# A change to a kernel

A Trainium2 kernel in Tile. Each change is traced through the code before it is run; then its result is given, and at the end why.

## The inputs

From the reference program:

~~~python
D_MODEL = 1024
BATCH = 1
SEQ = 512
DEPTH = 2
HEAD_DIM = 64
N_HEADS = D_MODEL // HEAD_DIM
SB_HEADS = N_HEADS // 2
NSA_HEADS = N_HEADS - SB_HEADS
NSA_KV_GROUPS = 2
FOX_HEADS = N_HEADS
CMP_LEN = 32
CMP_STRIDE = 16
SEL_LEN = 64
SEL_TOP = 16
WINDOW = 512
N_BRANCH = 3
Q_BLOCK = 128
ROPE_THETA = 500000.0
ROT_DIM = HEAD_DIM // 4
D_FF = 256 * ((8 * D_MODEL // 3 + 255) // 256)
CONV_WIDTH = 3
NORM_EPS = 1e-6
N_EVEN = (DEPTH + 1) // 2
N_ODD = DEPTH // 2
SB_W = SB_HEADS * HEAD_DIM
NSA_QW = NSA_HEADS * HEAD_DIM
NSA_KVW = NSA_KV_GROUPS * HEAD_DIM
EVEN_SPLITS = (SB_W, SB_W, SB_W, NSA_QW) + (NSA_KVW,) * 6 + (NSA_HEADS * N_BRANCH,)
EVEN_IN = sum(EVEN_SPLITS)
FOX_W = FOX_HEADS * HEAD_DIM
ODD_SPLITS = (FOX_W, FOX_W, FOX_W, FOX_HEADS)
ODD_IN = sum(ODD_SPLITS)
kernel_name = 'hybrid_stickbreak_nsa_fox_convffn'
_drawn_inputs = setup_inputs
def setup_inputs(seed: int = 0) -> dict:
    key = jax.random.key(seed)
    k = jax.random.split(key, 17)
    def nrm(kk, shape, scale):
        return jax.random.normal(kk, shape, jnp.float32) * scale
    d = D_MODEL
    lc = CMP_LEN * HEAD_DIM
    return {
        'x': nrm(k[0], (BATCH, SEQ, d), 1.0),
        'attn_norm': 1.0 + nrm(k[1], (DEPTH, d), 0.02),
        'ffn_norm': 1.0 + nrm(k[2], (DEPTH, d), 0.02),
        'ev_w_in': nrm(k[3], (N_EVEN, d, EVEN_IN), d ** -0.5),
        'ev_cmp_pos_k': nrm(k[4], (N_EVEN, CMP_LEN, HEAD_DIM), 0.2),
        'ev_cmp_pos_v': nrm(k[5], (N_EVEN, CMP_LEN, HEAD_DIM), 0.2),
        'ev_cmp_w_k': nrm(k[6], (N_EVEN, lc, HEAD_DIM), lc ** -0.5),
        'ev_cmp_w_v': nrm(k[7], (N_EVEN, lc, HEAD_DIM), lc ** -0.5),
        'ev_w_out': nrm(k[8], (N_EVEN, SB_W + NSA_QW, d), (SB_W + NSA_QW) ** -0.5),
        'od_w_in': nrm(k[9], (N_ODD, d, ODD_IN), d ** -0.5),
        'od_b_f': 2.0 + nrm(k[10], (N_ODD, FOX_HEADS), 0.5),
        'od_w_out': nrm(k[11], (N_ODD, FOX_W, d), FOX_W ** -0.5),
        'ffn_w_in': nrm(k[12], (DEPTH, d, 2 * D_FF), d ** -0.5),
        'ffn_conv_w': nrm(k[13], (DEPTH, CONV_WIDTH, D_FF), CONV_WIDTH ** -0.5),
        'ffn_conv_b': nrm(k[14], (DEPTH, D_FF), 0.02),
        'ffn_w_out': nrm(k[15], (DEPTH, D_FF, d), D_FF ** -0.5),
        'final_norm': 1.0 + nrm(k[16], (d,), 0.02),
    }
def setup_inputs(seed=0):
    import zlib
    import numpy as np
    out = dict(_drawn_inputs(seed))
    spreads = {}
    factors = {'attn_norm': 3.165,
     'ffn_norm': 2.782,
     'ev_cmp_pos_k': 8.0,
     'ffn_conv_b': 4.187,
     'final_norm': 2.864}
    for name, (base, spread) in spreads.items():
        noise = np.random.default_rng([zlib.crc32(name.encode()), seed]).standard_normal(out[name].shape)
        drawn = base * np.exp(spread * noise) if base else spread * noise
        out[name] = jnp.asarray(drawn.astype(out[name].dtype))
    for name, factor in factors.items():
        out[name] = (out[name] * factor).astype(out[name].dtype)
    return out
~~~

## The kernel

This version passes the check below. Parts that the changes do not touch are left out, as marked.

~~~python
from contextlib import ExitStack
import numpy as np
import concourse.bass as bass
import concourse.tile as tile
from concourse import mybir
from concourse._compat import with_exitstack
F32 = mybir.dt.float32
F32R = mybir.dt.float32r
BF = mybir.dt.bfloat16
AF = mybir.ActivationFunctionType
ALU = mybir.AluOpType
AX = mybir.AxisListType
PSUM = bass.MemoryType.PSUM
P = 128
SEQ = 512
D = 1024
NK = D // P
NF = 22
NB = SEQ // P
NEG = -1.0e30
EPS = 1e-6
POFF = ({0: 0, 1: 512, 3: 896, 2: 1024}, {2: 1280, 0: 1536, 1: 2048, 3: 2432})
TGRP = (((0, 0),), ((0, 1), (0, 3)), ((0, 2), (1, 2)), ((1, 0),), ((1, 1), (1, 3)))
EOFF = [0, 128, 384, 768]
NPERM = [0, 4, 1, 5, 2, 6, 3, 7]
class Fill:
    def __init__(self):
        self.q = []
    def add(self, *gens):
        self.q.extend([g, False] for g in gens)
    def _start(self, n):
        for it in self.q[:n]:
            if not it[1]:
                it[1] = True
                next(it[0])
    def step(self, n):
        while n > 0 and self.q:
            self._start(2)
            try:
                if next(self.q[0][0]) == "wait":
                    return
                n -= 1
            except StopIteration:
                self.q.pop(0)
    def all(self):
        while self.q:
            self.step(1)
    def get(self, d, key):
        while key not in d:
            self.step(1)
        return d[key]
def pipeline(pairs, fill, steps):
    p1 = p2 = None
    for n, h in enumerate(list(pairs) + [None, None]):
        seq = []
        if h is not None:
            seq.append(lambda: (h.S((3,)), h.S((2,))))
        if p2 is not None:
            seq.append(p2.V)
        if p1 is not None:
            seq.append(lambda: p1.T(0))
        if h is not None:
            seq.append(lambda: h.N(2))
        if p1 is not None:
            seq.append(lambda: p1.T(1))
        if h is not None:
            seq.append(lambda: h.S((0, 1)))
        if p1 is not None:
            seq.append(lambda: p1.T(2))
        if h is not None:
            seq.append(lambda: h.N(0))
        if p1 is not None:
            seq += [lambda: p1.T(3), lambda: p1.T(4)]
        f = steps(n)
        done = 0
        for m, a in enumerate(seq):
            a()
            want = f * (m + 1) // len(seq)
            fill.step(want - done)
            done = want
        p2, p1 = p1, h
@with_exitstack
def trunk(ctx, tc, A):
    nc = tc.nc
    pe, act, dve, pool, sp = nc.tensor, nc.scalar, nc.vector, nc.gpsimd, nc.sync
    EP = ctx.enter_context
    cp = EP(tc.tile_pool(name="cp", bufs=1))
    xp = EP(tc.tile_pool(name="xp", bufs=1))
    wp = EP(tc.tile_pool(name="wp", bufs=2))
    pp = EP(tc.tile_pool(name="pp", bufs=2, space=PSUM))
    def mm(out, l, r, st, sp_):
        pe.matmul(out, l, r, start=st, stop=sp_)
    def s_banks():
        return pp.tile([P, 2, SEQ], F32, tag="s", bufs=2, name="s")
    def s_bank():
        return s_banks()[:, 0]
    def table(last=None):
        if last is None:
            return act.preload_act_table_set("natural_log_exp_and_others").ins
        with tc.issue_after(last):
            return act.preload_act_table_set("natural_log_exp_and_others").ins
    table()
    silu = []
    X, XX = [], []
    def load_x():
        X.clear()
        XX.clear()
        for c in range(0, NK, 2):
            t = xp.tile([P, 2, SEQ], F32, tag=f"x{c // 2}", name=f"x{c // 2}")
            XX.append(t)
            for h in range(2):
                sp.dma_start(t[:, h], A["x"][c + h])
                X.append(t[:, h])
    def spare(n, shape, name, dt=F32):
        return xp.tile(shape, dt, tag=f"x{n}", name=name)
    XH = [xp.tile([P, SEQ], F32R, name=f"xh{c}") for c in range(NK)]
    XL = [xp.tile([P, SEQ], F32R, name=f"xl{c}") for c in range(NK)]
    ng = cp.tile([P, 5, NK], F32, name="ng")
    act.dma_start(ng, A["ng"])
    rstd = cp.tile([P, SEQ], F32, name="rstd")
    rtok = cp.tile([P, NB], F32, name="rtok")
    ident = cp.tile([P, P], F32, name="ident")
    maskb = cp.tile([P, 2, 2, P], BF, name="maskb")
    mk = cp.tile([P, SEQ], F32, name="mk")
    ones = cp.tile([P, P], F32, name="ones")
    conv = cp.tile([P, 2, NF, 4], F32, name="conv")
    mask32 = wp.tile([P, 2, 2, P], F32, tag="sq", bufs=2, name="mask32")
    def load_consts():
        for t, n in ((ones, "ones"), (ident, "ident"), (mask32, "mask2"), (mk, "mk"), (conv, "conv")):
            sp.dma_start(t, A[n])
        pool.tensor_copy(maskb, mask32)
    def weights(src, shape, alloc=None):
        w = wp.tile(shape, F32, tag="wraw", bufs=2, name="wraw")
        sp.dma_start(w, src)
        if alloc is not None:
            h, l = alloc(shape)
        else:
            h = wp.tile(shape, F32R, tag="whi", bufs=2, name="whi")
            l = wp.tile(shape, F32R, tag="wlo", bufs=2, name="wlo")
        act.copy(h, w)
        dve.tensor_sub(l, w, h.bitcast(F32))
        return h, l
    def unit(src, use):
        h, l = weights(src, [P, NK, P])
        yield
        ps = pp.tile([P, SEQ], F32, tag="mm", bufs=2, name="mm")
        for k in range(NK):
            mm(ps, h[:, k], XH[k], k == 0, False)
            mm(ps, l[:, k], XH[k], False, False)
            mm(ps, h[:, k], XL[k], False, k == NK - 1)
            if k == NK - 1:
                use(ps)
            yield
    def vgroup(srcs, n, use, allocs=(None, None)):
        ws = [weights(s, [P, NK // 2, n], a) for s, a in zip(srcs, allocs)]
        yield
        for tb in range(NB):
            t = slice(tb * P, tb * P + P)
            ps = pp.tile([P, SEQ], F32, tag="mm", bufs=2, name="mm")
            for k in range(NK):
                h, l = ws[k // 4]
                o = ps[:, 0:n]
                mm(o, XH[k][:, t], h[:, k % 4], k == 0, False)
                mm(o, XH[k][:, t], l[:, k % 4], False, False)
                mm(o, XL[k][:, t], h[:, k % 4], False, k == NK - 1)
                if k == NK - 1:
                    use(tb, ps)
                if k % 2 == 1:
                    yield
    ACC = [None]
    def squares(c, eng=pool):
        sq = wp.tile([P, SEQ], F32, tag="sq", bufs=2, name="sq")
        act.activation(sq, X[c], AF.Square)
        if c == 0:
            ACC[0] = cp.tile([P, SEQ], F32, tag="acc", name="acc")
            eng.tensor_copy(ACC[0], sq)
        else:
            eng.tensor_add(ACC[0], ACC[0], sq)
    def feed(c, layer):
        scale_x(c, layer)
        squares(c)
    def scale_x(c, layer):
        g = ng[:, layer, c:c + 1]
        act.activation(XH[c], X[c], AF.Copy, scale=g)
        dve.scalar_tensor_tensor(XL[c], X[c], g, XH[c].bitcast(F32), op0=ALU.mult, op1=ALU.subtract)
    def inv_sqrt(r, ss, n):
        t = wp.tile([P, SEQ], F32, tag="sq", bufs=2, name="rs_t")
        u = wp.tile([P, SEQ], F32, tag="sq", bufs=2, name="rs_u")
        t, u = t[:, :n], u[:, :n]
        dve.tensor_scalar(t, ss, 1.0 / D, EPS, op0=ALU.mult, op1=ALU.add)
        act.activation(u, t, AF.Ln)
        act.activation(r, u, AF.Exp, scale=-0.5)
        dve.tensor_mul(u, r, r)
        dve.scalar_tensor_tensor(u, t, -0.5, u, op0=ALU.mult, op1=ALU.mult)
        dve.scalar_tensor_tensor(r, u, 1.5, r, op0=ALU.add, op1=ALU.mult)
    def finish(srcs, oh, ol):
        n = len(oh)
        m = NK - 1
        ws = [weights(src, [P, kn, P]) for src, kn in srcs]
        hw = [(h[:, k], l[:, k]) for (h, l), (_, kn) in zip(ws, srcs) for k in range(kn)]
        pss = []
        for b in range(2):
            t = slice(256 * b, 256 * b + 256)
            ps = pp.tile([P, SEQ], F32, tag="mm", bufs=2, name="mm")
            pss.append(ps)
            for k in range(n):
                h, l = hw[k]
                mm(ps[:, 0:256], h, oh[k][:, t], k == 0, False)
                mm(ps[:, 0:256], l, oh[k][:, t], False, False)
                mm(ps[:, 0:256], h, ol[k][:, t], False, k == n - 1)
        for b in range(2):
            t = slice(256 * b, 256 * b + 256)
            dve.tensor_add(X[m][:, t], X[m][:, t], pss[b][:, 0:256])
            sq = wp.tile([P, 256], F32, tag="sq", bufs=2, name="sq")
            act.activation(sq, X[m][:, t], AF.Square)
            act.activation(X[m][:, t], X[m][:, t], AF.Copy, scale=ng[:, 4, m:m + 1])
            dve.tensor_add(ACC[0][:, t], ACC[0][:, t], sq)
            ps = s_bank()
            mm(ps[:, 0:256], ones, ACC[0][:, t], True, True)
            inv_sqrt(rstd[:, t], ps[:, 0:256], 256)
            for c in range(NK):
                (pool if c in (1, 3, 4) else dve).tensor_mul(X[c][:, t], X[c][:, t], rstd[:, t])
                if c % 2 == 1:
                    sp.dma_start(A["out"][c - 1:c + 1, :, t].rearrange("c p s -> p c s"), XX[c // 2][:, :, t])
    def norm_stats(tok):
        ps = s_bank()
        mm(ps, ones, ACC[0], True, True)
        inv_sqrt(rstd, ps, SEQ)
        if tok:
            ps2 = s_bank()
            for tb in range(NB):
                mm(ps2[:, tb:tb + 1], ACC[0][:, tb * P:tb * P + P], ones[:, 0:1], True, True)
            inv_sqrt(rtok, ps2[:, :NB], NB)
    def evac(qp, ps, scale, tag, bufs):
        f = qp.tile([P, SEQ], F32, tag=tag, bufs=bufs, name=tag)
        if scale == 1.0:
            dve.tensor_mul(f, ps, rstd)
        else:
            dve.scalar_tensor_tensor(f, ps, scale, rstd, op0=ALU.mult, op1=ALU.mult)
        return f
    def put_v(vt, h0, nh, tb, ps, c0):
        src = ps[:, c0:c0 + nh * 64].rearrange("p (h d) -> p h d", d=64)
        act.activation(vt[:, h0:h0 + nh, tb], src, AF.Copy, scale=rtok[:, tb:tb + 1])
    HALF = (slice(0, 64), slice(64, 128))
    class Pair:
        def __init__(self, ap, q, k, vt, vh, get_o, first, last, bias=None, gate=None, extra=None, done=None):
            self.__dict__.update(locals())
            self.started = False
        def start(self):
            if self.started:
                return
            self.started = True
            self.q, self.k = self.q(), self.k()
            if self.bias is not None:
                self.bias = self.bias()
            self.e = self.ap.tile([P, 2, 1280], F32, tag="e", bufs=2, name="e")
            self.nm = self.ap.tile([P, 2, NB], F32, tag="nm", bufs=2, name="nm")
            self.dn = self.ap.tile([P, 2, NB], F32, tag="dn", bufs=2, name="dn")
# ... lines 259 to 285 left out
        def N(self, b):
            dn = self.dn[:, :, b:b + 2]
            dve.reciprocal(dn, dn)
            if self.gate is not None:
                dve.tensor_mul(dn, dn, self.gate[:, :, b:b + 2])
            for i in (b + 1, b):
                for hd in range(2):
                    ei = self.e[:, hd, EOFF[i]:EOFF[i] + P * (i + 1)]
                    pool.tensor_scalar(ei, ei, self.dn[:, hd, i:i + 1], 1.0, op0=ALU.mult, op1=ALU.mult)
        def T(self, n):
            if n == 0:
                self.ph = self.ap.tile([P, 2560], F32, tag="ph", bufs=1, name="ph")
            ps = pp.tile([P, SEQ], F32, tag="t", bufs=1, name="t")
            for hd, j in TGRP[n]:
                for i in range(j, NB):
                    o = POFF[hd][j] - 512 * n + (i - j) * P
                    pe.transpose(ps[:, o:o + P], self.e[:, hd, EOFF[i] + j * P:EOFF[i] + j * P + P], ident)
            act.copy(self.ph[:, 512 * n:512 * n + 512], ps)
            if self.extra is not None and n == 4:
                self.extra.T()
        def V(self):
            vt, o = self.vt(), self.get_o()
            for j in (0, 1, 3, 2):
                w = SEQ - j * P
                for hd, r in enumerate(HALF):
                    p0 = POFF[hd][j]
                    mm(o[r, j * P:SEQ], vt[:, self.vh + hd, j], self.ph[:, p0:p0 + w],
                       self.first and j == 0, self.last and j == 2)
            if self.done is not None:
                self.done(o)
    class SbPair(Pair):
        def S(self, ii):
            def more(ps, r, i):
                for n in range(2):
                    mm(ps[:, i * P:i * P + P], maskb[r, 0, n], maskb[r, 1, n], False, n == 1)
# ... lines 321 to 324 left out
            lt = self.ap.tile([P, 2, SEQ], F32, tag="lt", bufs=2, name="lt")
# ... lines 326 to 337 left out
        def N(self, b):
            pass
    def out_pair(of, oh, ol):
        act.copy(oh, of)
        dve.tensor_sub(ol, of, oh.bitcast(F32))
    def proj(m, srcs, oh, ol, use=None, ready=None):
        n = len(oh)
        ws = [(weights(src, [P, kn, P]), kn) for src, kn in srcs]
        yield
        while ready is not None and not ready():
            yield "wait"
        ps = pp.tile([P, SEQ], F32, tag="mm", bufs=2, name="mm")
        k = 0
        for (h, l), kn in ws:
            for kk in range(kn):
                mm(ps, h[:, kk], oh[k], k == 0, False)
                mm(ps, l[:, kk], oh[k], False, False)
                mm(ps, h[:, kk], ol[k], False, k == n - 1)
                k += 1
                if k == n:
                    dve.tensor_add(X[m], X[m], ps)
                    if use is not None:
                        use(m)
                yield
    def layer0():
        with ExitStack() as es:
            qp = es.enter_context(tc.tile_pool(name="qp0", bufs=2))
            ap = es.enter_context(tc.tile_pool(name="ap0", bufs=2))
            c0 = es.enter_context(tc.tile_pool(name="c0", bufs=1))
            rc = c0.tile([P, SEQ], F32, tag="rc", name="rc")
            rs = c0.tile([P, SEQ], F32, tag="rs", name="rs")
            OH = [c0.tile([P, SEQ], F32R, name=f"oh{c}") for c in range(4)]
            OL = [c0.tile([P, SEQ], F32R, name=f"ol{c}") for c in range(4)]
            def o_tiles(c):
                if c >= 4 and c % 2 == 0:
                    t = ap.tile([P, 4, SEQ], F32R, tag="vtA" if c == 4 else "vtB", bufs=1, name=f"o{c}")
                    for d in range(2):
                        OH.append(t[:, d])
                        OL.append(t[:, 2 + d])
                return OH[c], OL[c]
            gates = c0.tile([P, NB, 24], F32, name="gates")
            gate = c0.tile([P, 3, 8, NB], F32, name="gate")
            Q, K, VT = {}, {}, {}
            def rope(f):
                s = ap.tile([P, SEQ], F32, tag="swp", bufs=1, name="swp")
                pool.memset(s, 0.0)
                for b in (0, 64):
                    sp.dma_start(s[b:b + 8], f[b + 8:b + 16])
                    sp.dma_start(s[b + 8:b + 16], f[b:b + 8])
                u = ap.tile([P, SEQ], F32, tag="rp", bufs=1, name="rp")
                dve.tensor_mul(u, s, rs)
                dve.tensor_mul(f, f, rc)
                dve.tensor_add(f, f, u)
            def q_use(key, rp):
                def use(ps):
                    f = evac(qp, ps, 0.125, "q", 3)
                    if rp:
                        rope(f)
                    Q[key] = f
                return use
            def k_use(key, rp):
                def use(ps):
                    f = evac(qp, ps, 1.0, "k", 3)
                    if rp:
                        rope(f)
                    K[key] = f
                return use
            def v_use(key, j):
                def use(tb, ps):
                    if tb == 0:
                        tag = "vn" if key == "n" else "vt" + "AB"[key]
                        VT["new"] = ap.tile([P, 4, NB, 64], F32, tag=tag, bufs=1, name="vt")
                    put_v(VT["new"], 0, 4, tb, ps, 0)
                    act.activation(gates[:, tb, 8 * j:8 * j + 8], ps[:, 256:264], AF.Exp, scale=nrt[:, tb:tb + 1])
                    if tb == NB - 1:
                        VT[key] = VT["new"]
                return use
            U = A["wu0"]
            v_own = (lambda sh: (ap.tile(sh, F32R, tag="vhi", bufs=1, name="vhi"), ap.tile(sh, F32R, tag="vlo", bufs=1, name="vlo")), None)
            v_sp = [lambda sh, n=n: (spare(2 * n, sh, "vhi", F32R), spare(2 * n + 1, sh, "vlo", F32R)) for n in range(2)]
            def wv(g):
                a = A[f"wv0_{g}"]
                return [a[0], a[1]]
            OF = {}
            def new_o():
                o = pp.tile([P, SEQ], F32, tag="o", bufs=1, name="o")
                return o
            def pair_done(c):
                def done(o):
                    out_pair(o, *o_tiles(c))
                    OF[c] = True
                return done
            nrt = c0.tile([P, NB], F32, name="nrt")
            cm = c0.tile([P, NB, 32], F32, name="cm")
            cv = c0.tile([P, NB], F32, name="cv")
            fl = Fill()
            fl.add(unit(U[0], q_use(0, False)))
            fl._start(1)
            load_x()
            for c in range(NK):
                scale_x(c, 0)
            fl.add(unit(U[4], k_use(0, False)), vgroup(wv(0), 264, v_use(0, 0), v_sp))
            fl._start(2)
            load_consts()
            for c in range(NK):
                squares(c, dve)
            fl.step(NK - 1)
            norm_stats(True)
            dve.tensor_scalar(nrt, rtok, -1.0, None, op0=ALU.mult)
            sp.dma_start(rc, A["ropec"])
            sp.dma_start(rs, A["ropes"])
            sp.dma_start(cm, A["cmask"])
            sp.dma_start(cv, A["cvalid"])
            fl.all()
            T2 = {}
            def c_use(key):
                def use(ps):
                    f = evac(qp, ps, 1.0, "k", 3)
                    t2 = spare(0 if key == "k" else 3, [P, 2, SEQ], "t2")
                    for g in range(2):
                        sp.dma_start(t2[0:64, g], f[g * 64:g * 64 + 64])
                        sp.dma_start(t2[64:128, g, 0:SEQ - 1], f[g * 64:g * 64 + 64, 1:SEQ])
                    pt = c0.tile([P, 16], F32, name="pos" + key)
                    sp.dma_start(pt, A["pos" + key])
                    wc = spare(1, [P, 16, 64], "wc")
                    sp.dma_start(wc, A["wc" + key])
                    gt = spare(2, [P, 16, 2, 31], "gt")
                    for g in range(2):
                        for half in range(2):
                            v = t2[:, g, half * 16:half * 16 + 496]
                            v = v.rearrange("p (c r two) -> p r c two", r=8, two=2)[:, :, :, 0]
                            b = pt[:, half * 8:half * 8 + 8].unsqueeze(2).to_broadcast([P, 8, 31])
                            dve.tensor_add(gt[:, half * 8:half * 8 + 8, g], v, b)
                    T2[key] = (gt, wc)
                return use
            def compress(key):
                yield
                gt, wc = T2[key]
                ps2 = pp.tile([P, SEQ], F32, tag="mm", bufs=2, name="mm")
                for lp in range(16):
                    gg = gt[:, lp].rearrange("p g c -> p (g c)")
                    if key == "k":
                        mm(ps2[0:64, 0:62], wc[:, lp], gg, lp == 0, lp == 15)
                    else:
                        mm(ps2[0:62, 0:64], gg, wc[:, lp], lp == 0, lp == 15)
                if key == "k":
                    kc = c0.tile([64, 2, 31], F32, name="kc")
                    dve.tensor_copy(kc.rearrange("p g c -> p (g c)"), ps2[0:64, 0:62])
                    ks = c0.tile([64, 62], F32, name="ks")
                    pool.memset(ks, 0.0)
                    kcf = kc.rearrange("p g c -> p (g c)")
                    sp.dma_start(ks[0:8], kcf[8:16])
                    sp.dma_start(ks[8:16], kcf[0:8])
                    tab = c0.tile([64, 2, 62], F32, name="ctab")
                    sp.dma_start(tab, A["ctab"])
                    dve.tensor_mul(kcf, kcf, tab[:, 0])
                    dve.tensor_mul(ks, ks, tab[:, 1])
                    dve.tensor_add(kcf, kcf, ks)
                    bd = c0.tile([P, 2, 32], F32, name="bd")
                    pool.memset(bd, 0.0)
                    for g in range(2):
                        sp.dma_start(bd[g * 64:g * 64 + 64, g, 0:31], kc[:, g])
                    T2["bd"] = bd
                else:
                    vc = c0.tile([64, 2, 64], F32R, name="vc")
                    act.copy(vc[0:62, 0], ps2[0:62, 0:64])
                    dve.tensor_sub(vc[0:62, 1], ps2[0:62, 0:64], vc[0:62, 0].bitcast(F32))
                    vz = c0.tile([P, 2, P], F32R, name="vz")
                    pool.memset(vz.bitcast(F32), 0.0)
                    for g in range(2):
                        c = slice(64 * g, 64 * g + 64)
                        for r, b in ((g * 32, 0), (64 + g * 32, 0), (g * 32, 1)):
                            sp.dma_start(vz[r:r + 31, b, c].bitcast(F32), vc[g * 31:g * 31 + 31, b].bitcast(F32))
                    T2["vz"] = vz
                yield
            def make_gates():
                g = gates.rearrange("p t c -> p (t c)")
                dve.tensor_scalar(g, g, 1.0, None, op0=ALU.add)
                dve.reciprocal(g, g)
                dve.tensor_copy(gate.rearrange("p b h t -> p t h b"),
                                gates.rearrange("p t (h b) -> p t h b", b=3))
            class Cmp:
                def __init__(self, p):
                    self.p = p
                def S(self):
# ... lines 523 to 528 left out
                    s = ap.tile([P, NB, 2, 32], F32, tag="cs", bufs=1, name="cs")
                    m = ap.tile([P, NB, 2], F32, tag="cmx", bufs=1, name="cmx")
# ... lines 531 to 534 left out
                    act.activation(s, s, AF.Exp)
                    dve.tensor_reduce(m, s, axis=AX.X, op=ALU.add)
                    dve.reciprocal(m, m)
                    dve.tensor_mul(m, m, cv.unsqueeze(2).to_broadcast([P, NB, 2]))
                    dve.tensor_mul(m, m, gate[:, 0, 2 * p:2 * p + 2].rearrange("p h t -> p t h"))
                    dve.tensor_tensor(s, s, m.unsqueeze(3).to_broadcast([P, NB, 2, 32]), op=ALU.mult)
                    self.s = s
                def T(self):
                    pt = pp.tile([P, SEQ], F32, tag="t", bufs=1, name="t")
                    for i in range(NB):
                        pe.transpose(pt[0:64, i * P:i * P + P], self.s[:, i].rearrange("p h c -> p (h c)"), ident)
                    pc = ap.tile([P, SEQ], F32R, tag="pc", bufs=1, name="pc")
                    act.copy(pc[0:64], pt[0:64])
                    dve.tensor_sub(pc[64:128], pt[0:64], pc[0:64].bitcast(F32))
                    self.pc = pc
            def nsa_pairs(p):
                box = []
                cmp = Cmp(p)
                def first_o():
                    o = new_o()
                    vz = fl.get(T2, "vz")
                    for b in range(2):
                        mm(o, vz[:, b], cmp.pc, b == 0, False)
                    box.append(o)
                    return o
                for b, key in ((1, "s"), (2, "w")):
                    yield Pair(ap, lambda: fl.get(Q, ("n", p)), lambda key=key: fl.get(K, key), lambda: fl.get(VT, "n"),
                               2 * (b - 1), first_o if b == 1 else (lambda: box[0]), False, b == 2,
                               gate=gate[:, b, 2 * p:2 * p + 2], extra=cmp if b == 1 else None,
                               done=pair_done(4 + p) if b == 2 else None)
            qk = lambda p: (unit(U[p], q_use(p, False)), unit(U[4 + p], k_use(p, False)))
            fl.add(*qk(1), *qk(2), vgroup(wv(1), 264, v_use(1, 1), v_own), *qk(3),
                   unit(U[12], c_use("k")), unit(U[13], c_use("v")), unit(U[8], q_use(("n", 0), True)),
                   unit(U[14], k_use("s", True)), compress("k"), compress("v"),
                   unit(U[15], k_use("w", True)), vgroup(wv(2), 264, v_use("n", 2), v_own))
            pairs = [SbPair(ap, lambda p=p: fl.get(Q, p), lambda p=p: fl.get(K, p), lambda p=p: fl.get(VT, p // 2),
                            2 * (p % 2), new_o, True, True, done=pair_done(p)) for p in range(4)]
            pairs += [h for p in range(4) for h in nsa_pairs(p)]
            part = lambda m: proj(m, [(A["wo0"][m][:, 0:4], 4)], OH[:4], OL[:4], ready=lambda: 3 in OF)
            nq = lambda p: unit(U[8 + p], q_use(("n", p), True))
            def mid():
                make_gates()
                load_x()
                yield
                yield
            fl.add(nq(1), mid(), part(0), part(1), nq(2), part(2), part(3), nq(3), part(4), part(5), part(6), part(7))
            pipeline(pairs, fl, lambda n: 32 if n < 4 else 6)
            fl.all()
            fl.add(*[proj(m, [(A["wo0"][m][:, 4:8], 4)], OH[4:], OL[4:], lambda m: feed(m, 1)) for m in range(NK)])
            fl.all()
    layer0()
    def ffn(layer, nl, final):
        with ExitStack() as es:
            fp = es.enter_context(tc.tile_pool(name=f"fp{layer}", bufs=2))
            fl = Fill()
            for half in range(2):
                GH, GL = [], []
                def pair(c):
                    cw = conv[:, layer, c]
                    box = []
                    def use_a(ps):
                        a = fp.tile([P, SEQ], F32, tag="a", bufs=2, name="a")
                        t = fp.tile([P, SEQ], F32, tag="tt", bufs=2, name="tt")
                        box.append(t)
                        dve.tensor_mul(a, ps, rstd)
                        act.activation(t, a, AF.Identity, bias=cw[:, 3:4], scale=cw[:, 2:3])
                        dve.scalar_tensor_tensor(t[:, 2:], a[:, :SEQ - 2], cw[:, 0:1], t[:, 2:], op0=ALU.mult, op1=ALU.add)
                        dve.scalar_tensor_tensor(t[:, 1:], a[:, :SEQ - 1], cw[:, 1:2], t[:, 1:], op0=ALU.mult, op1=ALU.add)
                        silu.append(act.activation(t, t, AF.Silu).ins)
                    def use_b(ps):
                        b = fp.tile([P, SEQ], F32, tag="b", bufs=2, name="b")
                        dve.tensor_mul(b, ps, rstd)
                        dve.tensor_mul(b, b, box[0])
                        gh = fp.tile([P, SEQ], F32R, tag="gh", bufs=14, name="gh")
                        gl = fp.tile([P, SEQ], F32R, tag="gl", bufs=14, name="gl")
                        act.copy(gh, b)
                        dve.tensor_sub(gl, b, gh.bitcast(F32))
                        GH.append(gh)
                        GL.append(gl)
# ... lines 614 to 632 left out
    def layer1():
        with ExitStack() as es:
            qp = es.enter_context(tc.tile_pool(name="qp1", bufs=2))
            ap = es.enter_context(tc.tile_pool(name="ap1", bufs=2))
            c1 = es.enter_context(tc.tile_pool(name="c1", bufs=1))
            OH = [c1.tile([P, SEQ], F32R, name=f"oh{c}") for c in range(NK - 1)]
            OL = [c1.tile([P, SEQ], F32R, name=f"ol{c}") for c in range(NK - 1)]
            def o_tiles(c):
                if c == NK - 1:
                    OH.append(c1.tile([P, SEQ], F32R, tag="lf", name="oh7"))
                    OL.append(c1.tile([P, SEQ], F32R, tag="uo", name="ol7"))
                return OH[c], OL[c]
            bf = c1.tile([P, 16], F32, name="bf")
            sp.dma_start(bf, A["bf"])
            dp = es.enter_context(tc.tile_pool(name="dp", bufs=1, space=bass.MemoryType.DRAM))
            cd = dp.tile([16, SEQ], F32, name="cd")
            lf = c1.tile([P, NB, 16], F32, tag="lf", name="lf")
            uo = c1.tile([P, SEQ], F32, tag="uo", name="uo")
            sp.dma_start(uo, A["uo"])
            Q, K, VT = {}, {}, {}
            U = A["wu1"]
            def q_use(key):
                def use(ps):
                    Q[key] = evac(qp, ps, 0.125, "q", 3)
                return use
            def k_use(key):
                def use(ps):
                    K[key] = evac(qp, ps, 1.0, "k", 3)
                return use
            def v_use(g):
                def use(tb, ps):
                    if tb == 0:
                        VT["new"] = ap.tile([P, 4, NB, 64], F32, tag="vt", bufs=2, name="vt")
                    vt = VT["new"]
                    if tb == NB - 1:
                        VT[g] = vt
                    if g == 0:
                        y = c1.tile([P, 16], F32, name="fy")
                        ab = c1.tile([P, 16], F32, name="fab")
                        dve.scalar_tensor_tensor(y, ps[:, 256:272], rtok[:, tb:tb + 1], bf, op0=ALU.mult, op1=ALU.add)
                        act.activation(ab, y, AF.Abs)
                        act.activation(ab, ab, AF.Exp, scale=-1.0)
                        act.activation(ab, ab, AF.Ln, bias=1.0)
                        dve.tensor_scalar(y, y, 0.0, None, op0=ALU.min)
                        dve.tensor_sub(lf[:, tb], y, ab)
                    put_v(vt, 0, 4, tb, ps, 0)
                return use
            def wv(g):
                a = A[f"wv1_{g}"]
                return [a[0], a[1]]
            def cums():
                ps = s_bank()
                for tb in range(NB):
                    mm(ps[0:16, tb * P:SEQ], lf[:, tb], uo[:, 0:SEQ - tb * P], tb == 0, tb == NB - 1)
                cs = wp.tile([16, SEQ], F32, tag="sq", bufs=2, name="csum")
                act.activation(cs, ps[0:16], AF.Copy, scale=-1.0)
                sp.dma_start(cd, cs)
            fl = Fill()
            fl.add(unit(U[0], q_use(0)), vgroup(wv(0), 272, v_use(0)), unit(U[8], k_use(0)))
            fl.step(NK - 1)
            norm_stats(True)
            fl.get(VT, 0)
            fl.step(2)
            cums()
            fl.all()
            OF = {}
            def new_o():
                o = pp.tile([P, SEQ], F32, tag="o", bufs=1, name="o")
                return o
            def pair_done(c):
                def done(o):
                    out_pair(o, *o_tiles(c))
                    OF[c] = True
                return done
            CB = {}
            def gates(p):
                cb = ap.tile([P, 2, 1280], F32, tag="cb", bufs=2, name="cb")
                for i in reversed(range(NB)):
                    w = P * (i + 1)
                    sp.dma_start(cb[:, :, EOFF[i]:EOFF[i] + w],
                                 cd[2 * p:2 * p + 2, 0:w].unsqueeze(0).to_broadcast([P, 2, w]))
                    d = cb[:, :, EOFF[i] + w - P:EOFF[i] + w]
                    pool.tensor_tensor(d, d, mk[:, 384:512].unsqueeze(1).to_broadcast([P, 2, P]), op=ALU.add)
                CB[p] = cb
            part = lambda m: proj(m, [(A["wo1"][m][:, 0:4], 4)], OH[:4], OL[:4], ready=lambda: 3 in OF)
            qk = lambda p: (unit(U[p], q_use(p)), unit(U[8 + p], k_use(p)))
            v_l1 = lambda sh: (ap.tile(sh, F32R, tag="vhi", bufs=1, name="vhi"), ap.tile(sh, F32R, tag="vlo", bufs=1, name="vlo"))
            vg = lambda g: vgroup(wv(g), 256, v_use(g), (v_l1, None))
            fl.add(*qk(1), *qk(2), vg(1), *qk(3), *qk(4), vg(2), *qk(5), *qk(6), vg(3), *qk(7))
            fl.add(*[part(m) for m in range(NK)])
            pairs = [Pair(ap, lambda p=p: fl.get(Q, p), lambda p=p: fl.get(K, p), lambda p=p: fl.get(VT, p // 2),
                          2 * (p % 2), new_o, True, True, bias=lambda p=p: bias(p), done=pair_done(p)) for p in range(8)]
            gates(0)
            def bias(p):
                if p < 7:
                    gates(p + 1)
                return CB.pop(p)
            pipeline(pairs, fl, lambda n: 24)
            fl.all()
            fl.add(*[proj(m, [(A["wo1"][m][:, 4:8], 4)], OH[4:], OL[4:], lambda m: feed(m, 3)) for m in range(NK)])
            fl.all()
    layer1()
    def last(m):
        squares(m)
        act.activation(X[m], X[m], AF.Copy, scale=ng[:, 4, m:m + 1])
    ffn(1, 4, last)
def _units(w):
    k, n = w.shape
    return np.ascontiguousarray(w.reshape(k // P, P, n // P, P).transpose(2, 1, 0, 3))
def _vg(w):
    n = w.shape[1]
    return np.ascontiguousarray(w.reshape(2, 4, P, n).transpose(0, 2, 1, 3))
def _consts():
    f = np.float32
    inv = (f(500000.0) ** (-(np.arange(8, dtype=f) * f(2.0) / f(16)))).astype(f)
    def rope(pos):
        ang = (pos.astype(f)[:, None] * inv[None, :]).astype(f)
        c, s = np.cos(ang).astype(f), np.sin(ang).astype(f)
        C = np.ones((64, len(pos)), f)
        S = np.zeros((64, len(pos)), f)
        C[0:8], C[8:16] = c.T, c.T
        S[0:8], S[8:16] = -s.T, s.T
        return C, S
    C, S = rope(np.arange(SEQ))
    c2, s2 = rope(np.arange(31) * 16 + 31)
    q = np.arange(P)
    tok = np.arange(SEQ).reshape(NB, P).T
    end = np.append(np.arange(31) * 16 + 31, 10 ** 6)
    cmask = np.where(end[None, None, :] <= tok[:, :, None], 0.0, NEG).astype(f)
# ... lines 762 to 767 left out
        mk=np.concatenate([np.zeros((P, 384), f), np.where(q[None, :] <= q[:, None], 0.0, NEG).astype(f)], 1),
        uo=np.concatenate([(q[:, None] <= q[None, :]).astype(f), np.ones((P, 384), f)], 1),
        ones=np.ones((P, P), f),
# ... lines 771 to 782 left out
    sq, sk, sv, nq, kc, vc, ksl, vsl, kwn, vwn, g = [w[:, o[n]:o[n + 1]] for n in range(11)]
# ... lines 784 to 808 left out
def kernel(**inputs):
    import concourse.bacc as bacc
    from concourse.bass_utils import run_bass_kernel_spmd
    arrays = layout(inputs)
    nc = bacc.Bacc("TRN2", target_bir_lowering=False, num_devices=1)
    A = {n: nc.dram_tensor(n, a.shape, mybir.dt.from_np(a.dtype), kind="ExternalInput").ap() for n, a in arrays.items()}
    A["out"] = nc.dram_tensor("out", (NK, P, SEQ), F32, kind="ExternalOutput").ap()
    with tile.TileContext(nc) as tc:
        trunk(tc, A)
    r = run_bass_kernel_spmd(nc, [arrays], core_ids=[0])
    return np.ascontiguousarray(r.results[0]["out"].reshape(D, SEQ).T)[None]
~~~

## The check

Each version is built for the chip and then run in the instruction-level simulator with its race detector on. The run must end, and the outputs must be finite and agree with the reference within bounds. A version can fail by a data race, a semaphore race, a deadlock, NaN or inf, wrong values, a read of memory that it has not written, or a refusal by the build. The simulator fills memory that was never written with NaN and refuses most reads of bytes that still belong to an earlier tile. Tile gives a tile its slot at its first write; tiles of one tag take their slots in the order in which the code first writes them, while other ready work may be reordered; a deadlock over slots is found when the kernel is built.

## Change 1, to the kernel above

~~~diff
--- before.py
+++ after.py
@@ -99,24 +99,22 @@
             return act.preload_act_table_set("natural_log_exp_and_others").ins
         with tc.issue_after(last):
             return act.preload_act_table_set("natural_log_exp_and_others").ins
-    table()
     silu = []
     X, XX = [], []
-    def load_x():
+    def load_x(first=False):
         X.clear()
         XX.clear()
         for c in range(0, NK, 2):
             t = xp.tile([P, 2, SEQ], F32, tag=f"x{c // 2}", name=f"x{c // 2}")
             XX.append(t)
             for h in range(2):
-                sp.dma_start(t[:, h], A["x"][c + h])
+                (act if first and c + h in (0, 2) else sp).dma_start(t[:, h], A["x"][c + h])
                 X.append(t[:, h])
     def spare(n, shape, name, dt=F32):
         return xp.tile(shape, dt, tag=f"x{n}", name=name)
     XH = [xp.tile([P, SEQ], F32R, name=f"xh{c}") for c in range(NK)]
     XL = [xp.tile([P, SEQ], F32R, name=f"xl{c}") for c in range(NK)]
     ng = cp.tile([P, 5, NK], F32, name="ng")
-    act.dma_start(ng, A["ng"])
     rstd = cp.tile([P, SEQ], F32, name="rstd")
     rtok = cp.tile([P, NB], F32, name="rtok")
     ident = cp.tile([P, P], F32, name="ident")
@@ -129,8 +127,21 @@
         for t, n in ((ones, "ones"), (ident, "ident"), (mask32, "mask2"), (mk, "mk"), (conv, "conv")):
             sp.dma_start(t, A[n])
         pool.tensor_copy(maskb, mask32)
-    def weights(src, shape, alloc=None):
+    def warm():
+        z = cp.tile([P, SEQ], BF, name="zero")
+        pool.memset(z, 0.0)
+        ps = pp.tile([P, SEQ], F32, tag="t", bufs=1, name="t")
+        for n in range(8):
+            mm(ps, z[:, 0:P], z, n == 0, n == 7)
+    def weights(src, shape, alloc=None, pieces=1):
         w = wp.tile(shape, F32, tag="wraw", bufs=2, name="wraw")
+        if pieces > 1:
+            h = wp.tile(shape, F32R, tag="whi", bufs=2, name="whi")
+            l = wp.tile(shape, F32R, tag="wlo", bufs=2, name="wlo")
+            n = shape[1] // pieces
+            for c in range(0, shape[1], n):
+                sp.dma_start(w[:, c:c + n], src[:, c:c + n])
+            return h, l, w
         sp.dma_start(w, src)
         if alloc is not None:
             h, l = alloc(shape)
@@ -140,10 +151,10 @@
         act.copy(h, w)
         dve.tensor_sub(l, w, h.bitcast(F32))
         return h, l
-    def unit(src, use):
-        h, l = weights(src, [P, NK, P])
+    def unit(src, use, ps=None, hl=None):
+        h, l = weights(src, [P, NK, P]) if hl is None else hl
         yield
-        ps = pp.tile([P, SEQ], F32, tag="mm", bufs=2, name="mm")
+        ps = pp.tile([P, SEQ], F32, tag="mm", bufs=2, name="mm") if ps is None else ps()
         for k in range(NK):
             mm(ps, h[:, k], XH[k], k == 0, False)
             mm(ps, l[:, k], XH[k], False, False)
@@ -183,12 +194,14 @@
         g = ng[:, layer, c:c + 1]
         act.activation(XH[c], X[c], AF.Copy, scale=g)
         dve.scalar_tensor_tensor(XL[c], X[c], g, XH[c].bitcast(F32), op0=ALU.mult, op1=ALU.subtract)
+    eps = cp.tile([P, 1], F32, name="eps")
+    pool.memset(eps, EPS)
     def inv_sqrt(r, ss, n):
         t = wp.tile([P, SEQ], F32, tag="sq", bufs=2, name="rs_t")
         u = wp.tile([P, SEQ], F32, tag="sq", bufs=2, name="rs_u")
         t, u = t[:, :n], u[:, :n]
         dve.tensor_scalar(t, ss, 1.0 / D, EPS, op0=ALU.mult, op1=ALU.add)
-        act.activation(u, t, AF.Ln)
+        act.activation(u, ss, AF.Ln, bias=eps, scale=1.0 / D)
         act.activation(r, u, AF.Exp, scale=-0.5)
         dve.tensor_mul(u, r, r)
         dve.scalar_tensor_tensor(u, t, -0.5, u, op0=ALU.mult, op1=ALU.mult)
@@ -198,36 +211,52 @@
         m = NK - 1
         ws = [weights(src, [P, kn, P]) for src, kn in srcs]
         hw = [(h[:, k], l[:, k]) for (h, l), (_, kn) in zip(ws, srcs) for k in range(kn)]
-        pss = []
-        for b in range(2):
-            t = slice(256 * b, 256 * b + 256)
-            ps = pp.tile([P, SEQ], F32, tag="mm", bufs=2, name="mm")
-            pss.append(ps)
-            for k in range(n):
+        parts = (slice(0, 320), slice(320, SEQ))
+        st = s_banks()[:, 0]
+        pss, sqs = [], []
+        def products(b, ks):
+            t = parts[b]
+            w = t.stop - t.start
+            if b == len(pss):
+                pss.append(pp.tile([P, SEQ], F32, tag="mm", bufs=2, name="mm"))
+            ps = pss[b][:, 0:w]
+            for k in ks:
                 h, l = hw[k]
-                mm(ps[:, 0:256], h, oh[k][:, t], k == 0, False)
-                mm(ps[:, 0:256], l, oh[k][:, t], False, False)
-                mm(ps[:, 0:256], h, ol[k][:, t], False, k == n - 1)
-        for b in range(2):
-            t = slice(256 * b, 256 * b + 256)
-            dve.tensor_add(X[m][:, t], X[m][:, t], pss[b][:, 0:256])
-            sq = wp.tile([P, 256], F32, tag="sq", bufs=2, name="sq")
-            act.activation(sq, X[m][:, t], AF.Square)
-            act.activation(X[m][:, t], X[m][:, t], AF.Copy, scale=ng[:, 4, m:m + 1])
-            dve.tensor_add(ACC[0][:, t], ACC[0][:, t], sq)
-            ps = s_bank()
-            mm(ps[:, 0:256], ones, ACC[0][:, t], True, True)
-            inv_sqrt(rstd[:, t], ps[:, 0:256], 256)
-            for c in range(NK):
-                (pool if c in (1, 3, 4) else dve).tensor_mul(X[c][:, t], X[c][:, t], rstd[:, t])
-                if c % 2 == 1:
-                    sp.dma_start(A["out"][c - 1:c + 1, :, t].rearrange("c p s -> p c s"), XX[c // 2][:, :, t])
+                mm(ps, h, oh[k][:, t], k == 0, False)
+                mm(ps, l, oh[k][:, t], False, False)
+                mm(ps, h, ol[k][:, t], False, k == n - 1)
+        def square(b):
+            t = parts[b]
+            w = t.stop - t.start
+            dve.tensor_add(X[m][:, t], X[m][:, t], pss[b][:, 0:w])
+            sq = wp.tile([P, SEQ], F32, tag="sq", bufs=2, name="sq")
+            act.activation(sq[:, 0:w], X[m][:, t], AF.Square)
+            sqs.append(sq[:, 0:w])
+        def out(b):
+            t = parts[b]
+            w = t.stop - t.start
+            inv_sqrt(rstd[:, t], st[:, t], w)
+            for c in (0, 2, 1, 4, 3, 6, 5):
+                (pool if c in (1, 3, 5) else dve).tensor_mul(X[c][:, t], X[c][:, t], rstd[:, t])
+            dve.scalar_tensor_tensor(X[m][:, t], X[m][:, t], ng[:, 4, m:m + 1], rstd[:, t], op0=ALU.mult, op1=ALU.mult)
+            for c in range(0, NK, 2):
+                (act if c in (0, 4) else sp).dma_start(A["out"][c:c + 2, :, t].rearrange("c p s -> p c s"), XX[c // 2][:, :, t])
+        products(0, range(n))
+        square(0)
+        products(1, range(4))
+        mm(st, ones, ACC[0], True, False)
+        mm(st[:, parts[0]], ones, sqs[0], False, True)
+        products(1, range(4, n))
+        out(0)
+        square(1)
+        mm(st[:, parts[1]], ones, sqs[1], False, True)
+        out(1)
     def norm_stats(tok):
-        ps = s_bank()
+        st = s_banks()
+        ps, ps2 = st[:, 0], st[:, 1]
         mm(ps, ones, ACC[0], True, True)
         inv_sqrt(rstd, ps, SEQ)
         if tok:
-            ps2 = s_bank()
             for tb in range(NB):
                 mm(ps2[:, tb:tb + 1], ACC[0][:, tb * P:tb * P + P], ones[:, 0:1], True, True)
             inv_sqrt(rtok, ps2[:, :NB], NB)
@@ -431,17 +460,31 @@
             cm = c0.tile([P, NB, 32], F32, name="cm")
             cv = c0.tile([P, NB], F32, name="cv")
             fl = Fill()
-            fl.add(unit(U[0], q_use(0, False)))
-            fl._start(1)
-            load_x()
+            h, l, w = weights(U[0], [P, NK, P], pieces=4)
+            load_x(True)
+            act.dma_start(ng, A["ng"])
+            table()
+            warm()
             for c in range(NK):
+                if c % 2 == 0:
+                    k = slice(c, c + 2)
+                    act.copy(h[:, k], w[:, k])
+                    dve.tensor_sub(l[:, k], w[:, k], h[:, k].bitcast(F32))
                 scale_x(c, 0)
-            fl.add(unit(U[4], k_use(0, False)), vgroup(wv(0), 264, v_use(0, 0), v_sp))
+            early = []
+            def early_bank():
+                if not early:
+                    early.append(s_banks())
+                early.append(True)
+                return early[0][:, len(early) - 2]
+            fl.add(unit(U[0], q_use(0, False), hl=(h, l)), unit(U[4], k_use(0, False)),
+                   unit(U[1], q_use(1, False), early_bank), unit(U[5], k_use(1, False), early_bank),
+                   vgroup(wv(0), 264, v_use(0, 0), v_sp))
             fl._start(2)
             load_consts()
             for c in range(NK):
                 squares(c, dve)
-            fl.step(NK - 1)
+            fl.step(3 * NK)
             norm_stats(True)
             dve.tensor_scalar(nrt, rtok, -1.0, None, op0=ALU.mult)
             sp.dma_start(rc, A["ropec"])
@@ -563,7 +606,7 @@
                                gate=gate[:, b, 2 * p:2 * p + 2], extra=cmp if b == 1 else None,
                                done=pair_done(4 + p) if b == 2 else None)
             qk = lambda p: (unit(U[p], q_use(p, False)), unit(U[4 + p], k_use(p, False)))
-            fl.add(*qk(1), *qk(2), vgroup(wv(1), 264, v_use(1, 1), v_own), *qk(3),
+            fl.add(*qk(2), vgroup(wv(1), 264, v_use(1, 1), v_own), *qk(3),
                    unit(U[12], c_use("k")), unit(U[13], c_use("v")), unit(U[8], q_use(("n", 0), True)),
                    unit(U[14], k_use("s", True)), compress("k"), compress("v"),
                    unit(U[15], k_use("w", True)), vgroup(wv(2), 264, v_use("n", 2), v_own))
@@ -578,7 +621,7 @@
                 yield
                 yield
             fl.add(nq(1), mid(), part(0), part(1), nq(2), part(2), part(3), nq(3), part(4), part(5), part(6), part(7))
-            pipeline(pairs, fl, lambda n: 32 if n < 4 else 6)
+            pipeline(pairs, fl, lambda n: 28 if n < 4 else 6)
             fl.all()
             fl.add(*[proj(m, [(A["wo0"][m][:, 4:8], 4)], OH[4:], OL[4:], lambda m: feed(m, 1)) for m in range(NK)])
             fl.all()
@@ -687,13 +730,26 @@
                 cs = wp.tile([16, SEQ], F32, tag="sq", bufs=2, name="csum")
                 act.activation(cs, ps[0:16], AF.Copy, scale=-1.0)
                 sp.dma_start(cd, cs)
+            CB = {}
+            def gates(p):
+                cb = ap.tile([P, 2, 1280], F32, tag="cb", bufs=2, name="cb")
+                for i in reversed(range(NB)):
+                    w = P * (i + 1)
+                    sp.dma_start(cb[:, :, EOFF[i]:EOFF[i] + w],
+                                 cd[2 * p:2 * p + 2, 0:w].unsqueeze(0).to_broadcast([P, 2, w]))
+                    d = cb[:, :, EOFF[i] + w - P:EOFF[i] + w]
+                    pool.tensor_tensor(d, d, mk[:, 384:512].unsqueeze(1).to_broadcast([P, 2, P]), op=ALU.add)
+                CB[p] = cb
             fl = Fill()
-            fl.add(unit(U[0], q_use(0)), vgroup(wv(0), 272, v_use(0)), unit(U[8], k_use(0)))
+            v_l1 = lambda sh: tuple(ap.tile([P, NK // 2, 272], F32R, tag=t, bufs=1, name=t)[:, :, 0:sh[2]] for t in ("vhi", "vlo"))
+            fl.add(unit(U[0], q_use(0)), vgroup(wv(0), 272, v_use(0), (v_l1, None)), unit(U[8], k_use(0)),
+                   unit(U[1], q_use(1)), unit(U[9], k_use(1)))
             fl.step(NK - 1)
             norm_stats(True)
             fl.get(VT, 0)
             fl.step(2)
             cums()
+            gates(0)
             fl.all()
             OF = {}
             def new_o():
@@ -704,30 +760,18 @@
                     out_pair(o, *o_tiles(c))
                     OF[c] = True
                 return done
-            CB = {}
-            def gates(p):
-                cb = ap.tile([P, 2, 1280], F32, tag="cb", bufs=2, name="cb")
-                for i in reversed(range(NB)):
-                    w = P * (i + 1)
-                    sp.dma_start(cb[:, :, EOFF[i]:EOFF[i] + w],
-                                 cd[2 * p:2 * p + 2, 0:w].unsqueeze(0).to_broadcast([P, 2, w]))
-                    d = cb[:, :, EOFF[i] + w - P:EOFF[i] + w]
-                    pool.tensor_tensor(d, d, mk[:, 384:512].unsqueeze(1).to_broadcast([P, 2, P]), op=ALU.add)
-                CB[p] = cb
             part = lambda m: proj(m, [(A["wo1"][m][:, 0:4], 4)], OH[:4], OL[:4], ready=lambda: 3 in OF)
             qk = lambda p: (unit(U[p], q_use(p)), unit(U[8 + p], k_use(p)))
-            v_l1 = lambda sh: (ap.tile(sh, F32R, tag="vhi", bufs=1, name="vhi"), ap.tile(sh, F32R, tag="vlo", bufs=1, name="vlo"))
             vg = lambda g: vgroup(wv(g), 256, v_use(g), (v_l1, None))
-            fl.add(*qk(1), *qk(2), vg(1), *qk(3), *qk(4), vg(2), *qk(5), *qk(6), vg(3), *qk(7))
+            fl.add(*qk(2), vg(1), *qk(3), *qk(4), vg(2), *qk(5), *qk(6), vg(3), *qk(7))
             fl.add(*[part(m) for m in range(NK)])
             pairs = [Pair(ap, lambda p=p: fl.get(Q, p), lambda p=p: fl.get(K, p), lambda p=p: fl.get(VT, p // 2),
                           2 * (p % 2), new_o, True, True, bias=lambda p=p: bias(p), done=pair_done(p)) for p in range(8)]
-            gates(0)
             def bias(p):
                 if p < 7:
                     gates(p + 1)
                 return CB.pop(p)
-            pipeline(pairs, fl, lambda n: 24)
+            pipeline(pairs, fl, lambda n: 22)
             fl.all()
             fl.add(*[proj(m, [(A["wo1"][m][:, 4:8], 4)], OH[4:], OL[4:], lambda m: feed(m, 3)) for m in range(NK)])
             fl.all()
~~~

### Trace

**1. The hunks, in order.**
- `table()` and the `ng` load move into `layer0`; `load_x(first)` issues chunks 0 and 2 from `act`.
- `warm()`: bf16 tile `zero`, eight matmuls into a tag `t` bank.
- `weights(pieces=4)`: four DMAs into `wraw`, with `h` and `l` unwritten; `unit` takes `ps` and `hl`.
- `eps` tile; `Ln` in `inv_sqrt` reads `ss` with `bias=eps`.
- `finish`: columns 0:320 and 320:512, one statistics bank `st`, new scaling and stores.
- `norm_stats`: both banks of one `s` tile.
- `layer0` opening: piecewise split, `early_bank` (tag `s`), four units, `fl.step(24)`.
- `qk(1)` leaves the second queue; steps 32 → 28.
- `layer1`: `gates` moves, `v_l1` has fixed width 272, units 1 and 9 come early, steps 24 → 22.

Partly left out: `_consts`, `ffn` (the caller of `finish`), `layout`, `pair`, `scores`.

**2. First reads.** `ng` is loaded after `load_x(True)` and before `scale_x(0, 0)`, its first reader. `warm` reads `z` after `pool.memset(z, 0.0)`, writes 512 fp32 columns and starts with `n == 0`. Its tile has no reader, so slot `t` frees after the eighth matmul. With `n = 8 // 4 = 2`, the pieces cover k 0:2 to 6:8, and the copies at c = 0, 2, 4, 6 cover the same ranges before any matmul of unit U0. `eps` is set before `layer0()` runs.

**3. `fl.step(24)` by hand.** `fl._start(2)` starts U0 and U4. After its first yield, each unit yields 8 times, and `use(ps)` comes before the 8th yield.
- Steps 1 to 8: U0, k = 0..7. At k = 7 `use(ps)` runs `q_use(0, False)`.
- U0 is popped without counting; `_start(2)` starts U1's weights.
- Steps 9 to 16: U4, with `k_use(0, False)` at k = 7.
- U4 is popped, and U5's weights start.
- Steps 17 to 24: U1 in `early[0][:, 0]`, with `q_use(1, False)` at k = 7.

All three `use` calls are traced before `norm_stats(True)`. The passing code had `fl.step(NK - 1)`, 7 steps, which ends at k = 6 of U0, one step short of its `use`.

**4. Who writes `rstd` before `evac` reads it?** `q_use` calls `evac(qp, ps, 0.125, "q", 3)`, which runs `dve.scalar_tensor_tensor(f, ps, scale, rstd, op0=ALU.mult, op1=ALU.mult)`. `k_use` runs `dve.tensor_mul(f, ps, rstd)`.

The writer of `rstd` is `inv_sqrt(rstd, ps, SEQ)` inside `norm_stats`, first through `act.activation(r, u, AF.Exp, scale=-0.5)`. `finish` also writes it, but only at the end of the kernel. `load_consts` loads `ones`, `ident`, `mask32`, `mk` and `conv`, not `rstd`. `trunk` has no memset of it.

In program order, three reads of all 128 × 512 elements of `rstd` come before its first write. Dependencies follow the traced order of accesses, so these reads have no producer to follow. The later `Exp` write is ordered after them as a write after a read. Reordering cannot bring the write forward past its readers. `rstd` is read without ever having been written, on every schedule.

**5. How that shows.** The tile gets its slot at its first write, which comes after the reads. Three outcomes fit the stated rules:
- a read of unwritten bytes is reported;
- the NaN fill passes into `Q[0]`, `K[0]` and `Q[1]`;
- the build objects to a reader of a tile that has no slot.

The Trainium skill does not say which. The access itself is a read of never-written memory, and it precedes any NaN that it produces.

**6. Is there a slot cycle at the opening?** Tag `mm` (2 slots): U0 and U4 take one each, and both are released by their `evac`, which waits on no `rstd` write in this order. Tag `s` (2 slots): the `early` tile takes one, `norm_stats` the other through its single `s_banks()`. U5 gets `early[0][:, 1]`, since `len(early) - 2` gives 0 and then 1. The `early` tile is released after U5's `evac`, which needs only the second slot's result.

Tags `whi` and `wlo`: U0 and U4 first, U1 after U0's matmuls, U5 after U4's. Tag `q` holds Q0, Q1 and later Q2 in 3 slots, the same for `k`. The `v_sp` tiles take tags `x0` to `x3` after `squares` has read `X`. The second source's `wraw` slot frees once the earlier split is done. No cycle appears here.

**7. `inv_sqrt`.** `ss` in PSUM is now read by `dve.tensor_scalar` and by `act.activation(..., AF.Ln)`. The Trainium skill, "PSUM — Partial Sum Buffer", states that two engines on one bank and quadrant collide even when both read. Tile serialises two engines on one bank of a tile, and `ss` is one tile, so the pair is ordered. The value `ss / D + EPS` equals `t`.

**8. `finish`: does bank `st` accumulate correctly?**
- `mm(st, ones, ACC[0], True, False)` clears the bits and writes all 512 columns, setting them.
- `mm(st[:, parts[0]], ..., False, True)` adds `sqs[0]` on 0:320.
- After `out(0)`, `mm(st[:, parts[1]], ..., False, True)` is to add `sqs[1]` on 320:512.

The same skill page says the last-matmul flag leaves the bits set, so on the chip the third matmul adds. `products(1, range(4))` starts in `pss[1]`, another bank, and leaves `st` alone.

Tag `sq`: `sqs[0]` is released after its matmul, `rs_t` and `rs_u` take both slots, and `sqs[1]` follows the release of one of them. In `out(1)`, `rs_t` takes the free slot; `rs_u` waits for the matmul on `sqs[1]`, which is traced earlier. Scaling covers c = 0..6 by `rstd`, and chunk 7 by gain and `rstd`. The stores cover pairs 0, 2, 4, 6 for both column parts. Whether the builder accepts a matmul without start after a stop is not shown by the printed lines.

**9. `layer1`.** `fl.step(NK - 1)` is kept, so U0's `evac` follows `norm_stats(True)`. `fl.get(VT, 0)` ends after `use(3, ps)`, which writes `lf[:, 3]`. `fl.step(2)` then runs two k-steps of U8, and `cums()` writes `cd` before `gates(0)` reads it. `v_l1` slices 272 or 256 columns, and only the sliced columns are written and read. The growth is 16 columns × 4 × 4 B per tag. `vgroup` uses one `whi` slot, which leaves one for U8.

**10. Forecast.** One certain fault is step 4: `fl.step(3 * NK)` runs three `evac` calls that read `rstd` before `norm_stats(True)` writes it. It falls in the opening of layer 0, ahead of anything in `finish` or `layer1`. A build refusal, over the slotless tile, is only possible. NaN would be a consequence of the read. The expected first failure is a read of never-written memory at U0's `evac`.

Verdict before the run: it reads memory that it has not written, or goes out of bounds (chance of passing: 3 in 100).

### Result

The version read memory that it had not written, or went out of bounds.

~~~text
RuntimeError: Attempt to read data for sbuf tensor rstd_84 (id: 23) accessed memory that's uninitialized
~~~

## Why change 1 failed

Another version passed the same check. Against the failing version:

~~~diff
--- before.py
+++ after.py
@@ -212,7 +212,7 @@
         ws = [weights(src, [P, kn, P]) for src, kn in srcs]
         hw = [(h[:, k], l[:, k]) for (h, l), (_, kn) in zip(ws, srcs) for k in range(kn)]
         parts = (slice(0, 320), slice(320, SEQ))
-        st = s_banks()[:, 0]
+        st = s_banks()
         pss, sqs = [], []
         def products(b, ks):
             t = parts[b]
@@ -235,7 +235,7 @@
         def out(b):
             t = parts[b]
             w = t.stop - t.start
-            inv_sqrt(rstd[:, t], st[:, t], w)
+            inv_sqrt(rstd[:, t], st[:, b, 0:w], w)
             for c in (0, 2, 1, 4, 3, 6, 5):
                 (pool if c in (1, 3, 5) else dve).tensor_mul(X[c][:, t], X[c][:, t], rstd[:, t])
             dve.scalar_tensor_tensor(X[m][:, t], X[m][:, t], ng[:, 4, m:m + 1], rstd[:, t], op0=ALU.mult, op1=ALU.mult)
@@ -244,12 +244,13 @@
         products(0, range(n))
         square(0)
         products(1, range(4))
-        mm(st, ones, ACC[0], True, False)
-        mm(st[:, parts[0]], ones, sqs[0], False, True)
+        for b in range(2):
+            mm(st[:, b, 0:parts[b].stop - parts[b].start], ones, ACC[0][:, parts[b]], True, False)
+        mm(st[:, 0, 0:320], ones, sqs[0], False, True)
         products(1, range(4, n))
         out(0)
         square(1)
-        mm(st[:, parts[1]], ones, sqs[1], False, True)
+        mm(st[:, 1, 0:192], ones, sqs[1], False, True)
         out(1)
     def norm_stats(tok):
         st = s_banks()
@@ -484,7 +485,7 @@
             load_consts()
             for c in range(NK):
                 squares(c, dve)
-            fl.step(3 * NK)
+            fl.step(NK - 1)
             norm_stats(True)
             dve.tensor_scalar(nrt, rtok, -1.0, None, op0=ALU.mult)
             sp.dma_start(rc, A["ropec"])
~~~

The message names `rstd`, and the rule comes from the code: `evac` reads `rstd`, and in layer 0 its first writer is `inv_sqrt(rstd, ps, SEQ)` in `norm_stats`.

After its first yield a `unit` yields 8 times, with `use(ps)` before the 8th. `fl.step(3 * NK)` is 24 steps: 8 each for `U[0]`, `U[4]` and `U[1]`. Three `evac` calls are therefore traced ahead of `norm_stats(True)`, and all three read 128 × 512 elements of `rstd` that no earlier instruction writes. The message does not name the reader; it is likely the `scalar_tensor_tensor` for `q_use(0, False)`, the first of the three on `dve`.

The same `evac` lines stand in the passing kernel, where `fl.step(NK - 1)` protected them: 7 steps end at k = 6 of `U[0]`, one short of `use(ps)`. The repair restores that line, so every `evac` is traced after the write and depends on it. This cures the fault. The repair's other hunks lie in `finish`, at the end of the kernel: they give each column part its own bank of `st` and do not touch these reads. The runs shown do not tell whether those hunks were needed.

A chip would be harmed too (not run): by the code, `Q[0]`, `K[0]` and `Q[1]` would be scaled by whatever those SBUF bytes held instead of the norm factor.

The trace in hindsight. Steps 3 and 4 decided it: the count of 24 steps against 8 yields per unit holds, as does the list of writers of `rstd`. The result settles step 5: the kernel was built, and the simulator reported the unwritten read rather than a NaN. It also clears a build-time doubt: no slot cycle (step 6). The sums in `st` and the `layer1` order in steps 8 and 9 were not reached in this run. Step 8 rested on the left-out caller of `finish`, and step 6 on left-out readers of the `q` and `k` tiles.

To carry over. When a change raises a `fl.step(n)` count, count the yields to see which `use` callbacks now run, and check that every tile they read, here `rstd`, has its writer traced earlier.
